# A change to a kernel

A Trainium2 kernel in Tile. Each change is traced through the code before it is run; then its result is given, and at the end why.

## The inputs

From the reference program:

~~~python
D_MODEL = 2048
BATCH = 1
SEQ = 256
DEPTH = 1
D_MIX = D_MODEL
D_SSD = D_MIX // 2
SSD_HEAD_DIM = 64
SSD_HEADS = D_SSD // SSD_HEAD_DIM
SSD_GROUPS = 2
SSD_HEADS_PER_GROUP = SSD_HEADS // SSD_GROUPS
SSD_STATE = 128
SSD_CONV = 5
SSD_CHUNK = 128
SSD_CONV_DIM = D_SSD + 2 * SSD_GROUPS * SSD_STATE
D_POOL = D_MIX - D_SSD
POOL_WINDOWS = (2, 4, 8, 16)
POOL_GROUPS = len(POOL_WINDOWS)
POOL_GROUP_DIM = D_POOL // POOL_GROUPS
D_IN_PROJ = D_SSD + SSD_CONV_DIM + 2 * SSD_HEADS + D_POOL
D_FF = 5632
FFN_CONV = 3
D_PLE = 256
EPS = 1e-6
kernel_name = "hybrid_ssd_pool_convglu_encoder_block"
F32 = jnp.float32
_drawn_inputs = setup_inputs
def setup_inputs(seed: int = 0) -> dict:
    key = jax.random.key(seed)
    ks = jax.random.split(key, 24)
    nrm = lambda k, shape, s: jax.random.normal(k, shape, F32) * s
    gain = lambda k: 1.0 + 0.02 * jax.random.normal(k, (DEPTH, D_MODEL), F32)
    dt0 = jnp.exp(jax.random.uniform(ks[6], (DEPTH, 2, SSD_HEADS), F32,
                                     np.log(1e-3).astype(np.float32), np.log(1e-1).astype(np.float32)))
    dt_bias = dt0 + jnp.log(-jnp.expm1(-dt0))
    return {
        "x": jax.random.normal(ks[0], (BATCH, SEQ, D_MODEL), F32),
        "p": jax.random.normal(ks[1], (DEPTH, BATCH, SEQ, D_PLE), F32),
        "mix_norm_pre": gain(ks[2]),
        "mix_norm_post": gain(ks[3]),
        "w_in": nrm(ks[4], (DEPTH, D_MODEL, D_IN_PROJ), D_MODEL ** -0.5),
        "ssd_conv_w": nrm(ks[5], (DEPTH, SSD_CONV, SSD_CONV_DIM), SSD_CONV ** -0.5),
        "ssd_conv_b": nrm(ks[7], (DEPTH, SSD_CONV_DIM), 0.02),
        "ssd_dt_bias": dt_bias,
        "ssd_a_log": jnp.log(jax.random.uniform(ks[8], (DEPTH, 2, SSD_HEADS), F32, 1.0, 16.0)),
        "ssd_d": 1.0 + 0.1 * jax.random.normal(ks[9], (DEPTH, SSD_HEADS), F32),
        "ssd_norm": 1.0 + 0.02 * jax.random.normal(ks[10], (DEPTH, D_SSD), F32),
        "pool_w": nrm(ks[11], (DEPTH, POOL_GROUPS, POOL_GROUP_DIM, POOL_GROUP_DIM), POOL_GROUP_DIM ** -0.5),
        "pool_scale": 1.0 + 0.1 * jax.random.normal(ks[12], (DEPTH, D_POOL), F32),
        "w_out": nrm(ks[13], (DEPTH, D_MIX, D_MODEL), D_MIX ** -0.5),
        "ffn_norm_pre": gain(ks[14]),
        "ffn_norm_post": gain(ks[15]),
        "w_ffn_up": nrm(ks[16], (DEPTH, D_MODEL, 2 * D_FF), D_MODEL ** -0.5),
        "ffn_conv_w": nrm(ks[17], (DEPTH, FFN_CONV, D_FF), FFN_CONV ** -0.5),
        "ffn_conv_b": nrm(ks[18], (DEPTH, D_FF), 0.02),
        "w_ffn_down": nrm(ks[19], (DEPTH, D_FF, D_MODEL), D_FF ** -0.5),
        "ple_norm_pre": gain(ks[20]),
        "w_ple_gate": nrm(ks[21], (DEPTH, D_MODEL, D_MODEL), D_MODEL ** -0.5),
        "w_ple": nrm(ks[22], (DEPTH, D_PLE, D_MODEL), D_PLE ** -0.5),
        "ple_norm_post": gain(ks[23]),
    }
def setup_inputs(seed=0):
    import zlib
    import numpy as np
    out = dict(_drawn_inputs(seed))
    spreads = {}
    factors = {'mix_norm_pre': 2.885,
     'mix_norm_post': 4.029,
     'ssd_conv_b': 3.502,
     'ssd_norm': 5.457,
     'ffn_norm_pre': 3.78,
     'ffn_norm_post': 18.029,
     'ffn_conv_b': 5.53,
     'ple_norm_pre': 32.761,
     'ple_norm_post': 91.025,
     'ssd_d': 25.444}
    for name, (base, spread) in spreads.items():
        noise = np.random.default_rng([zlib.crc32(name.encode()), seed]).standard_normal(out[name].shape)
        drawn = base * np.exp(spread * noise) if base else spread * noise
        out[name] = __import__('jax').numpy.asarray(drawn.astype(out[name].dtype))
    for name, factor in factors.items():
        out[name] = (out[name] * factor).astype(out[name].dtype)
    return out
~~~

## The kernel

This version passes the check below.

~~~python
from contextlib import ExitStack, nullcontext
import numpy as np
import concourse.bacc as bacc
import concourse.bass as bass
import concourse.tile as tile
from concourse import mybir
from concourse.bass_utils import run_bass_kernel_spmd
from concourse.masks import make_identity
F32 = mybir.dt.float32
F32R = mybir.dt.float32r
AF = mybir.ActivationFunctionType
ALU = mybir.AluOpType
P = 128
L = 256
D = 2048
NK = D // P
DSSD = 1024
H = 16
DFF = 5632
NF = DFF // P
DPLE = 256
WINDOWS = (2, 4, 8, 16)
EPS = 1e-6
NAMES = [
    "x", "p", "mix_norm_pre", "mix_norm_post", "w_in", "ssd_conv_w", "ssd_conv_b", "ssd_dt_bias",
    "ssd_a_log", "ssd_d", "ssd_norm", "pool_w", "pool_scale", "w_out", "ffn_norm_pre",
    "ffn_norm_post", "w_ffn_up", "ffn_conv_w", "ffn_conv_b", "w_ffn_down", "ple_norm_pre",
    "w_ple_gate", "w_ple", "ple_norm_post",
]
V_MIX, V_SCW, V_SCB, V_SN, V_PS, V_FN = 0, 16, 76, 88, 96, 104
V_FCW, V_PN, V_FCB, V_N = 120, 252, 268, 312
def pool_matrix():
    m = np.zeros((len(WINDOWS), L, L), np.float32)
    for gi, k in enumerate(WINDOWS):
        for t in range(L):
            lo, hi = max(t - k // 2, 0), min(t + (k - k // 2), L)
            m[gi, lo:hi, t] = np.float32(1.0) / np.float32(hi - lo)
            m[gi, t, t] -= 1.0
    return m
def build(nc, a, out, tap=None):
    x, p = a["x"][0], a["p"][0, 0]
    w_in, w_out, w_up = a["w_in"][0], a["w_out"][0], a["w_ffn_up"][0]
    w_down, w_gate, w_ple = a["w_ffn_down"][0], a["w_ple_gate"][0], a["w_ple"][0]
    out = out[0]
    tap = tap or (lambda n, ap: None)
    def rows(ap):
        return ap.rearrange("(n p) -> n p", p=P)
    with tile.TileContext(nc) as tc, \
            tc.tile_pool(name="const", bufs=1) as cp, \
            tc.tile_pool(name="weights", bufs=1) as wp, \
            tc.tile_pool(name="pages", bufs=1) as gp, \
            tc.tile_pool(name="small", bufs=1) as sp, \
            ExitStack() as early, \
            tc.tile_pool(name="pmain", bufs=6, space=bass.MemoryType.PSUM) as pm, \
            tc.tile_pool(name="pmisc", bufs=2, space=bass.MemoryType.PSUM) as pc:
        def ins(r):
            return getattr(r, "ins", r)
        def page(name, dtype=F32):
            return gp.tile([P, 2048], dtype, tag="pg", bufs=13, name=name)
        def mid(name, dtype=F32):
            return gp.tile([P, 1024], dtype, tag="mid", bufs=3, name=name)
        def tiny(name, n=2):
            return sp.tile([P, n], F32, tag="tiny", bufs=40, name=name)
        def main(name):
            return [pm.tile([P, 512], F32, tag="main", name=f"{name}_{i}") for i in range(2)]
        def misc(name):
            return pc.tile([P, 512], F32, tag="misc", name=name)
        def mm(o, lhsT, rhs, start, stop):
            nc.tensor.matmul(o, lhsT, rhs, start=start, stop=stop, skip_group_check=True)
        ep = early.enter_context(tc.tile_pool(name="early", bufs=1))
        mhalf = cp.tile([P, 4], F32, name="mhalf")
        nc.gpsimd.memset(mhalf, -0.5)
        ident = cp.tile([P, P], F32, name="ident")
        make_identity(nc, ident)
        nc.scalar.activation(tiny("tables", 1), mhalf[:, 0:1], AF.Exp)
        acc, acc2 = [main(f"dtu{t}") for t in range(2)], main("dtu2")
        warm = acc2[1]
        for i in range(9):
            nc.tensor.transpose(warm[:, :P], ident, ident)
        xt = [page(f"x{t}") for t in range(2)]
        vrow = page("vrow")
        vr = vrow[:, :4 * P].rearrange("p (c f) -> p c f", c=4)
        def vload(eng, ch, r0, src, n):
            eng.dma_start(vr[r0:r0 + n, ch, :], src)
        vload(nc.scalar, 0, 0, rows(a["mix_norm_pre"][0]), 16)
        last = {}
        def load(dst, src, ahead=False):
            with tc.issue_after(last["dma"]) if last and not ahead else nullcontext():
                return ins(nc.sync.dma_start(dst, src))
        def xload(c):
            for t in range(2):
                last["dma"] = load(xt[t][:, c * 512:(c + 1) * 512], x[t * P:(t + 1) * P, c * 512:(c + 1) * 512])
        xload(0)
        vload(nc.gpsimd, 3, 0, a["ssd_conv_w"][0].rearrange("j (n p) -> (j n) p", p=P), 60)
        vload(nc.gpsimd, 3, 60, rows(a["ssd_conv_b"][0]), 12)
        vload(nc.gpsimd, 3, 72, rows(a["ssd_norm"][0]), 8)
        vload(nc.gpsimd, 3, 80, rows(a["pool_scale"][0]), 8)
        vload(nc.gpsimd, 3, 88, rows(a["ffn_norm_pre"][0]), 16)
        vload(nc.gpsimd, 1, 0, a["ffn_conv_w"][0, 0:2].rearrange("j (n p) -> (j n) p", p=P), 88)
        vload(nc.gpsimd, 2, 0, rows(a["ffn_conv_w"][0, 2]), 44)
        vload(nc.gpsimd, 2, 44, rows(a["ple_norm_pre"][0]), 16)
        vload(nc.gpsimd, 2, 60, rows(a["ffn_conv_b"][0]), 44)
        mask = ep.tile([P, 4, P], F32, name="mask")
        nc.gpsimd.dma_start(mask, a["masks"].rearrange("m p f -> p m f"))
        vt = cp.tile([P, V_N], F32, name="vt")
        dtb = ep.tile([P, 32], F32, name="dtb")
        alog = ep.tile([P, 32], F32, name="alog")
        dsk = ep.tile([P, H], F32, name="dsk")
        nc.gpsimd.dma_start(dtb, a["ssd_dt_bias"][0].rearrange("d h -> (d h)").partition_broadcast(P))
        nc.gpsimd.dma_start(alog, a["ssd_a_log"][0].rearrange("d h -> (d h)").partition_broadcast(P))
        nc.gpsimd.dma_start(dsk, a["ssd_d"][0].partition_broadcast(P))
        def vec(i):
            return vt[:, i:i + 1]
        def vturn(ch, c0, n):
            vps = misc(f"vps{ch}")
            nc.tensor.transpose(vps[:, :n], vr[:n, ch, :], ident[:n, :n])
            nc.vector.tensor_copy(vt[:, c0:c0 + n], vps[:, :n])
        vturn(0, 0, 16)
        def split(name, src, nel):
            hi = wp.tile([P, 1056], F32R, tag="whi", bufs=5, name=f"{name}h")
            lo = wp.tile([P, 1056], F32R, tag="wlo", bufs=5, name=f"{name}l")
            last["act"] = ins(nc.scalar.copy(hi[:, :nel], src))
            last["dve"] = ins(nc.vector.tensor_sub(lo[:, :nel], src, hi[:, :nel].bitcast(F32)))
            return hi, lo
        def raw(name, src, a_, b_):
            r = wp.tile([P, 2048], F32, tag="raw", bufs=3, name=name)
            last["dma"] = load(r[:, :a_ * b_].rearrange("p (a b) -> p a b", a=a_), src, True)
            return r
        class Panel:
            def __init__(self, name, nk=NK):
                self.hi = [page(f"{name}h{i}", F32R) for i in range(0, nk, 8)]
                self.lo = [page(f"{name}l{i}", F32R) for i in range(0, nk, 8)]
            def __call__(self, k):
                s = slice((k % 8) * L, (k % 8 + 1) * L)
                return self.hi[k // 8][:, s], self.lo[k // 8][:, s]
        def put(dst, src, scale):
            hi, lo = dst
            return (ins(nc.scalar.activation(hi, src, AF.Identity, scale=scale)),
                    ins(nc.vector.scalar_tensor_tensor(lo, src, scale, hi.bitcast(F32),
                                                       op0=ALU.mult, op1=ALU.subtract)))
        work = []
        def aside():
            for job in (work.pop(0) if work else ()):
                job()
        def token_major(name, w, c0, ks, get, acc, tail=1):
            group, nu = [], len(ks) // 2
            for u in range(nu):
                k0 = ks[2 * u]
                r = raw(f"{name}r{k0}", w[k0 * P:(k0 + 2) * P, c0:c0 + 1024]
                        .rearrange("(k p) c -> p k c", p=P), 2, 1024)
                for j in range(2):
                    group.append((k0 + j, *split(f"{name}{k0}_{j}", r[:, j * 1024:(j + 1) * 1024], 1024)))
                if nu - tail <= u < nu - 1:
                    continue
                order = [(t, n, g, q) for t in range(2) for n in range(2) for g in group for q in range(3)] \
                    if u == nu - 1 else \
                    [(t, n, g, q) for g in group for t in range(2) for q in range(3) for n in range(2)]
                for t, n, (k, wh, wl), q in order:
                    xh, xl = (v[:, t * P:(t + 1) * P] for v in get(k))
                    xx, ww = ((xh, wh), (xh, wl), (xl, wh))[q]
                    mm(acc[t][n], xx, ww[:, n * 512:(n + 1) * 512],
                       k == ks[0] and q == 0, k == ks[-1] and q == 2)
                group = []
                aside()
        def feature_major(name, w, c0, get, acc):
            for u in range(4):
                r = raw(f"{name}r{u}", w[u * 512:(u + 1) * 512, c0:c0 + 512]
                        .rearrange("(k p) c -> p k c", p=P), 4, 512)
                for j in range(2):
                    wh, wl = split(f"{name}{u}_{j}", r[:, j * 1024:(j + 1) * 1024], 1024)
                    for kk in range(2):
                        k = 4 * u + 2 * j + kk
                        xh, xl = get(k)
                        for f in range(4):
                            s = slice(kk * 512 + f * P, kk * 512 + (f + 1) * P)
                            for q, (ww, xx) in enumerate(((wh, xh), (wh, xl), (wl, xh))):
                                mm(acc[f // 2][:, f % 2 * L:(f % 2 + 1) * L], ww[:, s], xx,
                                   k == 0 and q == 0 and f % 2 == 0, k == NK - 1 and q == 2)
                aside()
        def rms(name, parts, scale, n=1):
            base = EPS
            for i, q in enumerate(parts):
                m = tiny(f"{name}m{i}", n)
                nc.gpsimd.tensor_scalar(m, q, scale, base, op0=ALU.mult, op1=ALU.add)
                base = m
            r = tiny(f"{name}r", n)
            nc.gpsimd.tensor_tensor(r, m, mhalf[:, :n], op=ALU.pow)
            return r
        def panel_chunk(name, pan, src, vcol, c):
            first = None
            for k in (4 * c, 4 * c + 2):
                ps = misc(f"{name}t{k}")
                for j in range(2):
                    for t in range(2):
                        nc.tensor.transpose(ps[:, (2 * j + t) * P:(2 * j + t + 1) * P],
                                            src[t][:, (k + j) * P:(k + j + 1) * P], ident)
                for j in range(2):
                    done = put(pan(k + j), ps[:, j * L:(j + 1) * L], vec(vcol + k + j))
                    first = first or done
            return first
        def row_rstd(name, src):
            r = []
            for t in range(2):
                q = tiny(f"{name}q{t}", 1)
                junk = page(f"{name}j{t}")
                nc.scalar.activation(junk, src[t], AF.Square, accum_out=q)
                r.append(rms(f"{name}{t}", [q], 1.0 / D))
            return r
        def along_tokens(name, r):
            rb = sp.tile([P, L], F32, tag="rb", bufs=1, name=name)
            ps = misc(f"{name}p")
            for t in range(2):
                w = mid(f"{name}w{t}")
                nc.vector.tensor_copy(w[:, :P], r[t][:, 0:1].to_broadcast([P, P]))
                mm(ps[:, t * P:(t + 1) * P], w[:, :P], ident, True, True)
            nc.vector.tensor_copy(rb, ps[:, :L])
            return rb
        def times_rows(name, acc, rb):
            o = mid(name)
            for i in range(2):
                nc.vector.tensor_tensor(o[:, i * 512:(i + 1) * 512].rearrange("p (f t) -> p f t", f=2),
                                        acc[i].rearrange("p (f t) -> p f t", f=2),
                                        rb.unsqueeze(1).to_broadcast([P, 2, L]), op=ALU.mult)
            return o
        def conv(name, acc, taps, wcol, wstep, bcol):
            cv = mid(name)
            half = taps // 2
            for f in range(4):
                o, i = cv[:, f * L:(f + 1) * L], acc[:, f * L:(f + 1) * L]
                nc.scalar.activation(o, i, AF.Identity, bias=vec(bcol + f), scale=vec(wcol + half * wstep + f))
                for j in range(taps):
                    d = j - half
                    if d == 0:
                        continue
                    lo, hi = max(0, -d), L - max(0, d)
                    nc.vector.scalar_tensor_tensor(o[:, lo:hi], i[:, lo + d:hi + d], vec(wcol + j * wstep + f),
                                                   o[:, lo:hi], op0=ALU.mult, op1=ALU.add)
            return cv
        hn = Panel("hn")
        front = panel_chunk("hn", hn, xt, V_MIX, 0)
        for i in range(9):
            nc.tensor.transpose(warm[:, :P], xt[1][:, 384:512], ident)
        c_dt = DSSD + 1536
        for u in range(0, NK, 2):
            if u % 4 == 0 and u:
                panel_chunk("hn", hn, xt, V_MIX, u // 4)
            r = [wp.tile([P, 2048], F32, tag="raw", bufs=3, name=f"dtur{u}"), page(f"dtur{u + 1}")]
            for j in range(2):
                last["dma"] = load(r[j][:, :1056], w_in[(u + j) * P:(u + j + 1) * P, c_dt:c_dt + 1056])
            if u % 4 == 0 and u < 12:
                xload(u // 4 + 1)
            for j in range(2):
                k = u + j
                with tc.issue_after(front[0]), tc.issue_after(front[1]):
                    wh, wl = split(f"dtu{k}", r[j][:, :1056], 1056)
                if k == 8:
                    half = last["act"], last["dve"]
                for t in range(2):
                    xh, xl = (v[:, t * P:(t + 1) * P] for v in hn(k))
                    for q, (xx, ww) in enumerate(((xh, wh), (xh, wl), (xl, wh))):
                        for n in range(3):
                            o = acc2[t][:, :352] if n == 2 else acc[t][n][:, :352]
                            mm(o, xx, ww[:, n * 352:(n + 1) * 352], k == 0 and q == 0, k == NK - 1 and q == 2)
        with tc.issue_after(half[0]), tc.issue_after(half[1]):
            rx = row_rstd("rx", xt)
            vturn(3, 16, 104)
            vturn(1, 120, 88)
            vturn(2, 208, 104)
            m_gt, m_lt = (ep.tile([P, P], F32R, name=n) for n in ("m_gt", "m_lt"))
            nc.vector.tensor_copy(m_gt, mask[:, 2, :])
            nc.vector.tensor_copy(m_lt, mask[:, 3, :])
            aneg = ep.tile([P, 32], F32, name="aneg")
            nc.scalar.activation(aneg, alog, AF.Exp)
            nc.gpsimd.tensor_scalar(aneg, aneg, -1.0, None, op0=ALU.mult)
            pt = page("pt")
            nc.gpsimd.dma_start(pt[:, :512].rearrange("p (t c) -> p t c", t=2), p.rearrange("(t p) c -> p t c", p=P))
            pth = cp.tile([P, 2, L], F32R, name="pth")
            ptl = cp.tile([P, 2, L], F32R, name="ptl")
            ps = misc("ptp")
            for k in range(2):
                for t in range(2):
                    nc.tensor.transpose(ps[:, (2 * k + t) * P:(2 * k + t + 1) * P],
                                        pt[:, t * 256 + k * P:t * 256 + (k + 1) * P], ident)
            pflat = ps.rearrange("p (k t) -> p k t", k=2)
            nc.scalar.copy(pth, pflat)
            nc.vector.tensor_sub(ptl, pflat, pth.bitcast(F32))
        pmat = page("pmat")
        load(pmat.rearrange("p (g s t) -> p g s t", g=4, s=2),
             a["pool_matrix"].rearrange("g (s p) t -> p g s t", p=P))
        poolw = page("poolw")
        load(poolw.rearrange("p (g c d) -> p g c d", g=4, c=2),
             a["pool_w"][0].rearrange("g (c p) d -> p g c d", p=P))
        dt = ep.tile([P, 2, 32], F32, name="dt")
        ut = page("u")
        for t in range(2):
            nc.vector.scalar_tensor_tensor(dt[:, t, :], acc[t][0][:, :32], rx[t], dtb, op0=ALU.mult, op1=ALU.add)
            nc.scalar.activation(ut[:, t * 1024:t * 1024 + 320], acc[t][0][:, 32:352], AF.Identity, scale=rx[t])
            nc.vector.tensor_scalar(ut[:, t * 1024 + 320:t * 1024 + 672], acc[t][1][:, :352], rx[t], None,
                                    op0=ALU.mult)
            nc.scalar.activation(ut[:, t * 1024 + 672:(t + 1) * 1024], acc2[t][:, :352], AF.Identity, scale=rx[t])
        rxb = along_tokens("rxb", rx)
        dtf = dt.rearrange("p t h -> p (t h)")
        e1, e2, e3 = (ep.tile([P, 64], F32, name=f"sp{i}") for i in range(3))
        nc.vector.tensor_scalar(e1, dtf, -1.0, None, op0=ALU.mult)
        nc.vector.tensor_tensor(e1, e1, dtf, op=ALU.min)
        nc.scalar.activation(e1, e1, AF.Exp)
        nc.vector.tensor_scalar(e2, e1, 2.0, None, op0=ALU.add)
        nc.vector.reciprocal(e2, e2)
        nc.vector.tensor_mul(e1, e1, e2)
        nc.vector.tensor_mul(e2, e1, e1)
        nc.vector.tensor_scalar(e3, e2, 1.0 / 15.0, None, op0=ALU.mult)
        for c in (13, 11, 9, 7, 5, 3):
            nc.vector.scalar_tensor_tensor(e3, e3, 1.0 / c, e2, op0=ALU.add, op1=ALU.mult)
        nc.vector.scalar_tensor_tensor(e3, e3, 1.0, e1, op0=ALU.add, op1=ALU.mult)
        nc.vector.tensor_scalar(e3, e3, 2.0, None, op0=ALU.mult)
        nc.vector.scalar_tensor_tensor(dtf, dtf, 0.0, e3, op0=ALU.max, op1=ALU.add)
        tap("dt", dtf)
        da = ep.tile([P, 2, 32], F32, name="da")
        dah = ep.tile([P, 2, 32], F32R, name="dah")
        dal = ep.tile([P, 2, 32], F32, name="dal")
        nc.vector.tensor_tensor(da, dt, aneg.unsqueeze(1).to_broadcast([P, 2, 32]), op=ALU.mult)
        nc.vector.tensor_copy(dah, da)
        nc.vector.tensor_sub(dal, da, dah.bitcast(F32))
        dec = ep.tile([P, 4, H], F32, name="dec")
        def decays():
            dps = misc("dps")
            for i, (m, t, d) in enumerate(((2, 0, 0), (3, 1, 1), (0, 1, 0), (1, 0, 1))):
                mm(dps[:, i * H:(i + 1) * H], mask[:, m, :], da[:, t, d * H:(d + 1) * H], True, True)
            nc.scalar.activation(dec.rearrange("p a h -> p (a h)"), dps[:, :64], AF.Exp)
            for d in range(2):
                nc.gpsimd.tensor_mul(dec[:, d, :], dec[:, d, :], dt[:, d, d * H:(d + 1) * H])
        ee = [page(f"E{t}") for t in range(2)]
        steps = {}
        def seg_prep(i):
            t, q = divmod(i, 4)
            ap_ = page(f"ap{i}", F32R).rearrange("p (a h l) -> p a h l", a=4, h=4)
            for j in range(4):
                d, src = j // 2, (dah.bitcast(F32), dal)[j % 2]
                hs = slice(d * H + 4 * q, d * H + 4 * q + 4)
                nc.gpsimd.tensor_tensor(ap_[:, j], src[:, t, hs].unsqueeze(2).to_broadcast([P, 4, P]),
                                        mask[:, d, :].unsqueeze(1).to_broadcast([P, 4, P]), op=ALU.mult)
            steps[i] = ap_
        def seg(i):
            t, q = divmod(i, 4)
            sps, ap_ = misc(f"seg{i}"), steps.pop(i)
            for j in range(4):
                mm(sps, (m_gt, m_lt)[j // 2], ap_[:, j].rearrange("p h l -> p (h l)"), j == 0, j == 3)
            nc.scalar.activation(ee[t][:, q * 512:(q + 1) * 512], sps, AF.Exp)
        cat = Panel.__new__(Panel)
        cat.hi, cat.lo = [None, page("cath1", F32R)], [None, page("catl1", F32R)]
        mixt = page("mixt")
        def pool_mix(g):
            ps = misc(f"mx{g}")
            for c in range(2):
                for s, (t0, t1) in enumerate(((0, P + 8), (P - 8, L))):
                    mm(ps[:, c * L + t0:c * L + t1],
                       ut[:, s * 1024 + g * 256 + c * P:s * 1024 + g * 256 + (c + 1) * P],
                       pmat[:, (2 * g + s) * L + t0:(2 * g + s) * L + t1], s == 0, s == 1)
            nc.vector.tensor_copy(mixt[:, g * 512:(g + 1) * 512], ps)
        def pool_map(g):
            ps = misc(f"pw{g}")
            for d in range(2):
                for c in range(2):
                    mm(ps[:, d * L:(d + 1) * L], poolw[:, (2 * g + c) * 256 + d * P:(2 * g + c) * 256 + (d + 1) * P],
                       mixt[:, (2 * g + c) * L:(2 * g + c + 1) * L], c == 0, c == 1)
            for d in range(2):
                put(cat(8 + 2 * g + d), ps[:, d * L:(d + 1) * L], vec(V_PS + 2 * g + d))
        cbm = page("cbm")[:, :1536].rearrange("p (m g s l) -> p m g s l", m=3, g=2, s=2)
        xs = page("xs")
        def cb(cv, g):
            ps = misc(f"cb{g}")
            for s in range(2):
                mm(ps[:, s * L:(s + 1) * L], cv[:, g * L + s * P:g * L + (s + 1) * P],
                   cv[:, (2 + g) * L:(3 + g) * L], True, True)
            for s in range(2):
                dg = ps[:, s * L + s * P:s * L + (s + 1) * P]
                og = ps[:, s * L + (1 - s) * P:s * L + (2 - s) * P]
                for d in range(2):
                    nc.vector.scalar_tensor_tensor(cbm[:, d, g, s, :], dg, 0.25, mask[:, d, :],
                                                   op0=ALU.mult, op1=ALU.mult)
                nc.scalar.activation(cbm[:, 2, g, s, :], og, AF.Copy, scale=0.25)
        def xs_turn(cv, slab):
            for t in range(2):
                ps = misc(f"xt{slab}{t}")
                for f in range(4):
                    nc.tensor.transpose(ps[:, f * P:(f + 1) * P], cv[:, f * L + t * P:f * L + (t + 1) * P], ident)
                nc.scalar.activation(xs[:, t * 1024 + slab * 512:t * 1024 + (slab + 1) * 512], ps, AF.Copy, scale=0.5)
        def xbc(slab):
            acc = main(f"xbc{slab}")
            feature_major(f"xb{slab}", w_in, DSSD + slab * 512, hn, acc)
            sc = times_rows(f"xr{slab}", acc, rxb)
            cv = conv(f"cv{slab}", sc, 5, V_SCW + 4 * slab, 12, V_SCB + 4 * slab)
            th = mid(f"th{slab}")
            nc.scalar.activation(th, cv, AF.Tanh, scale=0.5)
            nc.vector.scalar_tensor_tensor(cv, th, 1.0, cv, op0=ALU.add, op1=ALU.mult)
            return cv
        def weigh(t, g):
            w = mid(f"w{t}{g}")
            nc.gpsimd.tensor_tensor(w.rearrange("p (h l) -> p h l", h=8),
                                    cbm[:, 1, g, t, :].unsqueeze(1).to_broadcast([P, 8, P]),
                                    dt[:, t, H + 8 * g:H + 8 * g + 8].unsqueeze(2).to_broadcast([P, 8, P]),
                                    op=ALU.mult)
            for h in range(8):
                nc.vector.scalar_tensor_tensor(w[:, h * P:(h + 1) * P], cbm[:, 0, g, t, :],
                                               dt[:, t, 8 * g + h:8 * g + h + 1], w[:, h * P:(h + 1) * P],
                                               op0=ALU.mult, op1=ALU.add)
            es = ee[t][:, g * 1024:(g + 1) * 1024]
            nc.vector.tensor_mul(es, es, w)
        def by_head(ap_, n=H):
            return ap_.rearrange("p (h c) -> p h c", h=n)
        def far(t):
            xd[t] = page(f"xd{t}")[:, :1024]
            nc.gpsimd.tensor_tensor(by_head(xd[t]), by_head(xs[:, t * 1024:(t + 1) * 1024]),
                                    dec[:, t, :].unsqueeze(2).to_broadcast([P, H, 64]), op=ALU.mult)
        def skip(t):
            nc.gpsimd.tensor_tensor(by_head(y[:, t * 1024:(t + 1) * 1024]), by_head(xs[:, t * 1024:(t + 1) * 1024]),
                                    dsk.unsqueeze(2).to_broadcast([P, H, 64]), op=ALU.mult)
        def mix(t, g):
            c0 = t * 1024 + g * 512
            s = 1 - t
            po = misc(f"yo{t}{g}")
            mm(po, cbm[:, 2, g, s, :], xd[s][:, g * 512:(g + 1) * 512], True, True)
            tm = mid(f"ym{t}{g}")[:, :512]
            nc.vector.tensor_tensor(by_head(tm, 8), by_head(po, 8),
                                    dec[:, 2 + s, 8 * g:8 * g + 8].unsqueeze(2).to_broadcast([P, 8, 64]), op=ALU.mult)
            nc.gpsimd.tensor_add(y[:, c0:c0 + 512], y[:, c0:c0 + 512], tm)
            pd = misc(f"yd{t}{g}")
            for h in range(8):
                mm(pd[:, h * 64:(h + 1) * 64], ee[t][:, (8 * g + h) * P:(8 * g + h + 1) * P],
                   xs[:, c0 + h * 64:c0 + (h + 1) * 64], True, True)
            nc.vector.tensor_add(y[:, c0:c0 + 512], y[:, c0:c0 + 512], pd)
        def job(f, *args):
            return lambda: f(*args)
        xd = {}
        work.extend([
            [job(seg_prep, 0)],
            [job(seg_prep, 1), job(pool_mix, 0), job(pool_mix, 1)],
            [job(seg_prep, 2), job(pool_mix, 2), job(pool_mix, 3), job(decays)],
            [job(seg_prep, 3), job(seg, 0)],
        ])
        bc = xbc(2)
        work.extend([
            [job(seg_prep, 4), job(seg, 1), job(pool_map, 0), job(pool_map, 1)],
            [job(seg_prep, 5), job(seg, 2), job(cb, bc, 0), job(cb, bc, 1)],
            [job(seg_prep, 6), job(seg, 3), job(pool_map, 2), job(pool_map, 3)],
            [job(seg_prep, 7), job(seg, 4), job(weigh, 0, 0)],
        ])
        xa = xbc(0)
        work.extend([
            [job(seg, 5), job(weigh, 0, 1)],
            [job(seg, 6), job(xs_turn, xa, 0)],
            [job(seg, 7), job(weigh, 1, 0)],
            [job(weigh, 1, 1)],
        ])
        xb = xbc(1)
        y = page("y")
        work.extend([
            [],
            [],
            [],
            [job(xs_turn, xb, 1)],
            [job(far, 1), job(skip, 0), job(far, 0), job(skip, 1)],
            [job(mix, 0, 0)],
            [job(mix, 0, 1), job(mix, 1, 0)],
            [job(mix, 1, 1)],
        ])
        zacc = [main(f"z{t}") for t in range(2)]
        token_major("z", w_in, 0, list(range(NK)), hn, zacc)
        assert not work
        zt = page("zt")
        rz = [tiny(f"rz{t}", 3) for t in range(2)]
        for t in range(2):
            nc.gpsimd.tensor_scalar(rz[t][:, 0:1], rx[t], 0.5, None, op0=ALU.mult)
            nc.gpsimd.tensor_mul(rz[t][:, 1:2], rz[t][:, 0:1], rz[t][:, 0:1])
            nc.gpsimd.tensor_scalar(rz[t][:, 1:2], rz[t][:, 1:2], 2.0 / DSSD, None, op0=ALU.mult)
            zs = zt[:, t * 1024:(t + 1) * 1024]
            ys = y[:, t * 1024:(t + 1) * 1024]
            ss = tiny(f"ss{t}")
            for g in range(2):
                yg = ys[:, g * 512:(g + 1) * 512]
                zg = zs[:, g * 512:(g + 1) * 512]
                nc.scalar.activation(zg, zacc[t][g], AF.Tanh, scale=rz[t][:, 0:1])
                nc.vector.scalar_tensor_tensor(zg, zg, 1.0, zacc[t][g], op0=ALU.add, op1=ALU.mult)
                nc.vector.tensor_mul(yg, yg, zg)
                nc.scalar.activation(zg, yg, AF.Square, accum_out=ss[:, g:g + 1])
            r = rms(f"yn{t}", [ss], rz[t][:, 1:2], n=2)
            nc.gpsimd.tensor_scalar(r, r, rz[t][:, 0:1], None, op0=ALU.mult)
            for g in range(2):
                yg = ys[:, g * 512:(g + 1) * 512]
                nc.vector.tensor_scalar(yg, yg, r[:, g:g + 1], None, op0=ALU.mult)
        cat.hi[0], cat.lo[0] = page("cath0", F32R), page("catl0", F32R)
        def y_turn(k):
            ps = misc(f"yt{k}")
            for j in range(2):
                for t in range(2):
                    nc.tensor.transpose(ps[:, (2 * j + t) * P:(2 * j + t + 1) * P],
                                        y[:, t * 1024 + (k + j) * P:t * 1024 + (k + j + 1) * P], ident)
            for j in range(2):
                put(cat(k + j), ps[:, j * L:(j + 1) * L], vec(V_SN + k + j))
        work.extend([[], [], [job(y_turn, 0), job(y_turn, 2)], [job(y_turn, 4), job(y_turn, 6)]])
        def gload(name, src):
            g = cp.tile([P, D], F32, tag="gain", name=name)
            load(g, src.partition_broadcast(P))
            return g
        def sublayer(name, w, ks, get, gain, h, vnext):
            mg = [page(f"{name}m{t}") for t in range(2)]
            sq = [[], []]
            for half in range(2):
                acc = [main(f"{name}a{half}{t}") for t in range(2)]
                token_major(f"{name}{half}", w, half * 1024, ks, get, acc)
                for t in range(2):
                    for n in range(2):
                        q = tiny(f"{name}q{t}{half}{n}", 1)
                        junk = sp.tile([P, 512], F32, tag="junk", bufs=1, name=f"{name}j{t}{half}{n}")
                        c = slice(half * 1024 + n * 512, half * 1024 + (n + 1) * 512)
                        b = acc[t][n]
                        nc.scalar.activation(junk, b, AF.Square, accum_out=q)
                        nc.vector.tensor_mul(mg[t][:, c], b, gain[:, c])
                        sq[t].append(q)
            r = [rms(f"{name}{t}", sq[t], 1.0 / D) for t in range(2)]
            pan = Panel(f"{name}x")
            for c in range(4):
                s = slice(c * 512, (c + 1) * 512)
                for t in range(2):
                    nc.vector.scalar_tensor_tensor(h[t][:, s], mg[t][:, s], r[t], h[t][:, s],
                                                   op0=ALU.mult, op1=ALU.add)
                panel_chunk(f"{name}x", pan, h, vnext, c)
            return pan
        def ple(half):
            pl = page(f"pl{half}")
            acc = [main(f"ple{half}{t}") for t in range(2)]
            token_major(f"ple{half}", w_ple, half * 1024, [0, 1], lambda k: (pth[:, k, :], ptl[:, k, :]), acc)
            for t in range(2):
                for n in range(2):
                    nc.scalar.activation(pl[:, t * 1024 + n * 512:t * 1024 + (n + 1) * 512], acc[t][n],
                                         AF.Copy, scale=0.5)
            return pl
        early.close()
        lp = early.enter_context(tc.tile_pool(name="late", bufs=1))
        h = [page(f"h{t}") for t in range(2)]
        for t in range(2):
            load(h[t], x[t * P:(t + 1) * P, :])
        hf = sublayer("wo", w_out, list(range(8, 16)) + list(range(8)), cat, gload("gmix", a["mix_norm_post"][0]), h,
                      V_FN)
        tap("h1", h[0])
        pl = [ple(0)]
        rf = row_rstd("rf", h)
        rfb = along_tokens("rfb", rf)
        hid = [page(f"hid{i}") for i in range(6)]
        for s in range(DFF // 512):
            ga, va = main(f"ga{s}"), main(f"va{s}")
            feature_major(f"ug{s}", w_up, s * 512, hf, ga)
            sc = times_rows(f"gr{s}", ga, rfb)
            cv = conv(f"fc{s}", sc, 3, V_FCW + 4 * s, NF, V_FCB + 4 * s)
            nc.scalar.activation(cv, cv, AF.Gelu_apprx_tanh)
            nc.gpsimd.tensor_tensor(cv.rearrange("p (f t) -> p f t", f=4), cv.rearrange("p (f t) -> p f t", f=4),
                                    rfb.unsqueeze(1).to_broadcast([P, 4, L]), op=ALU.mult)
            feature_major(f"uv{s}", w_up, DFF + s * 512, hf, va)
            for i in range(2):
                c0 = (s % 2) * 1024 + i * 512
                nc.vector.tensor_mul(hid[s // 2][:, c0:c0 + 512], cv[:, i * 512:(i + 1) * 512], va[i])
        tap("hid0", hid[0])
        cur = {}
        def get_hid(k):
            if k % 2 == 0:
                t = lp.tile([P, 1024], F32R, tag="hs", bufs=2, name=f"hs{k}")
                src = hid[k // 8][:, (k % 8) * L:(k % 8 + 2) * L]
                nc.scalar.copy(t[:, :512], src)
                nc.vector.tensor_sub(t[:, 512:], src, t[:, :512].bitcast(F32))
                cur["t"] = t
            o = (k % 2) * L
            return cur["t"][:, o:o + L], cur["t"][:, 512 + o:512 + o + L]
        hcache = {}
        def hid_get(k):
            if k not in hcache:
                hcache.clear()
                k0 = k - k % 2
                hcache[k0], hcache[k0 + 1] = get_hid(k0), get_hid(k0 + 1)
            return hcache[k]
        hp = sublayer("dn", w_down, list(range(NF)), hid_get, gload("gffn", a["ffn_norm_post"][0]), h, V_PN)
        tap("h2", h[0])
        pl.append(ple(1))
        rp = row_rstd("rp", h)
        rh = [tiny(f"rh{t}", 1) for t in range(2)]
        for t in range(2):
            nc.gpsimd.tensor_scalar(rh[t], rp[t], 0.5, None, op0=ALU.mult)
        gple = gload("gple", a["ple_norm_post"][0])
        vg = [page(f"vg{t}") for t in range(2)]
        sq = [[], []]
        ro = {}
        def finish(t, cs):
            if t not in ro:
                ro[t] = rms(f"go{t}", sq[t], 1.0 / D)
            r = ro[t]
            for c in cs:
                s = slice(c * 512, (c + 1) * 512)
                if c == 2:
                    nc.scalar.activation(vg[t][:, s], vg[t][:, s], AF.Identity, scale=r)
                    nc.gpsimd.tensor_add(vg[t][:, s], vg[t][:, s], h[t][:, s])
                else:
                    nc.vector.scalar_tensor_tensor(vg[t][:, s], vg[t][:, s], r, h[t][:, s],
                                                   op0=ALU.mult, op1=ALU.add)
                nc.sync.dma_start(out[t * P:(t + 1) * P, s], vg[t][:, s])
        for half in range(2):
            acc = [main(f"gt{half}{t}") for t in range(2)]
            token_major(f"gt{half}", w_gate, half * 1024, list(range(NK)), hp, acc, 1 + half)
            for t in range(2):
                for n in range(2):
                    c = slice(half * 1024 + n * 512, half * 1024 + (n + 1) * 512)
                    th = mid(f"gth{half}{t}{n}")
                    v = th[:, :512]
                    nc.scalar.activation(v, acc[t][n], AF.Tanh, scale=rh[t])
                    nc.vector.scalar_tensor_tensor(v, v, 1.0, pl[half][:, t * 1024 + n * 512:t * 1024 + (n + 1) * 512],
                                                   op0=ALU.add, op1=ALU.mult)
                    q = tiny(f"gq{t}{half}{n}", 1)
                    nc.scalar.activation(th[:, 512:], v, AF.Square, accum_out=q)
                    nc.vector.tensor_mul(vg[t][:, c], v, gple[:, c])
                    sq[t].append(q)
                    if half == 1 and (t, n) == (1, 0):
                        finish(0, (3,))
                if half == 1:
                    finish(t, (0, 1, 2) if t == 0 else (0, 2, 1, 3))
def constants():
    j = np.arange(P)[:, None]
    l = np.arange(P)[None, :]
    masks = np.stack([j <= l, j >= l, j > l, j < l]).astype(np.float32)
    return {"masks": masks, "pool_matrix": pool_matrix()}
def kernel(**inputs):
    nc = bacc.Bacc("TRN2", target_bir_lowering=False, num_devices=1)
    arrays = {n: np.ascontiguousarray(inputs[n]) for n in NAMES}
    arrays.update(constants())
    aps = {n: nc.dram_tensor(n, v.shape, mybir.dt.from_np(v.dtype), kind="ExternalInput").ap()
           for n, v in arrays.items()}
    out = nc.dram_tensor("out", (1, L, D), F32, kind="ExternalOutput").ap()
    build(nc, aps, out)
    r = run_bass_kernel_spmd(nc, [arrays], core_ids=[0])
    return r.results[0]["out"]
~~~

## The check

Each version is built for the chip and then run in the instruction-level simulator with its race detector on. The run must end, and the outputs must be finite and agree with the reference within bounds. A version can fail by a data race, a semaphore race, a deadlock, NaN or inf, wrong values, a read of memory that it has not written, or a refusal by the build. The simulator fills memory that was never written with NaN and refuses most reads of bytes that still belong to an earlier tile. Tile gives a tile its slot at its first write; tiles of one tag take their slots in the order in which the code first writes them, while other ready work may be reordered; a deadlock over slots is found when the kernel is built. The race detector takes semaphore waits and drains, with what follows from them, as order. Queue order serves between TensorE's matmuls and transposes, except in the row-tile case below; on another engine it does not order a compute instruction's write after an earlier compute instruction's read, whatever the distance. It also counts as data races, when nothing orders them, two engines on one PSUM bank and 32-partition quadrant, reads included; two matmuls from different row tiles of one tiling mode into one bank and quadrant; and two Pool instructions in which different Q7 cores both read or both write the same 16 partitions, the cores being counted from each operand's start partition. A wait on an engine's compute instruction covers its earlier compute instructions. Most reads of SBUF or PSUM bytes last written under another tensor's name are refused, padding included.

## Change 1, to the kernel above

~~~diff
--- before.py
+++ after.py
@@ -87,10 +87,10 @@
         def load(dst, src, ahead=False):
             with tc.issue_after(last["dma"]) if last and not ahead else nullcontext():
                 return ins(nc.sync.dma_start(dst, src))
-        def xload(c):
+        def xload(c0, c1):
             for t in range(2):
-                last["dma"] = load(xt[t][:, c * 512:(c + 1) * 512], x[t * P:(t + 1) * P, c * 512:(c + 1) * 512])
-        xload(0)
+                last["dma"] = load(xt[t][:, c0:c1], x[t * P:(t + 1) * P, c0:c1])
+        xload(0, 256)
         vload(nc.gpsimd, 3, 0, a["ssd_conv_w"][0].rearrange("j (n p) -> (j n) p", p=P), 60)
         vload(nc.gpsimd, 3, 60, rows(a["ssd_conv_b"][0]), 12)
         vload(nc.gpsimd, 3, 72, rows(a["ssd_norm"][0]), 8)
@@ -239,7 +239,7 @@
         hn = Panel("hn")
         front = panel_chunk("hn", hn, xt, V_MIX, 0)
         for i in range(9):
-            nc.tensor.transpose(warm[:, :P], xt[1][:, 384:512], ident)
+            nc.tensor.transpose(warm[:, :P], xt[1][:, 128:256], ident)
         c_dt = DSSD + 1536
         for u in range(0, NK, 2):
             if u % 4 == 0 and u:
@@ -247,8 +247,10 @@
             r = [wp.tile([P, 2048], F32, tag="raw", bufs=3, name=f"dtur{u}"), page(f"dtur{u + 1}")]
             for j in range(2):
                 last["dma"] = load(r[j][:, :1056], w_in[(u + j) * P:(u + j + 1) * P, c_dt:c_dt + 1056])
+                if u + j == 0:
+                    xload(256, 512)
             if u % 4 == 0 and u < 12:
-                xload(u // 4 + 1)
+                xload((u + 4) * P, (u + 8) * P)
             for j in range(2):
                 k = u + j
                 with tc.issue_after(front[0]), tc.issue_after(front[1]):
@@ -619,7 +621,7 @@
                     if half == 1 and (t, n) == (1, 0):
                         finish(0, (3,))
                 if half == 1:
-                    finish(t, (0, 1, 2) if t == 0 else (0, 2, 1, 3))
+                    finish(t, (0, 1, 2) if t == 0 else (0, 1, 2, 3))
 def constants():
     j = np.arange(P)[:, None]
     l = np.arange(P)[None, :]
~~~

### Trace

1. The diff, hunk by hunk.
 - `xload(c)` becomes `xload(c0, c1)`, which loads columns c0:c1 of both `xt` pages. The call before the `vload` group shrinks from columns 0:512 to `xload(0, 256)`.
 - The nine second warm-up transposes read `xt[1][:, 128:256]` in place of `384:512`. They write `warm`, which is `acc2[1]`, one PSUM bank.
 - In the dtu loop, `xload(256, 512)` is added after the load of `r[0]`, when `u + j == 0`.
 - The later call becomes `xload((u + 4) * P, (u + 8) * P)`.
 - In the tail, `finish(1, ...)` takes the chunks in the order 0, 1, 2, 3 in place of 0, 2, 1, 3.
 - No new tile, tag, semaphore or pool appears.

2. Coverage of the columns of `xt[t]`.
 - The first call writes 0:256 and the trip u=0, j=0 writes 256:512.
 - Then the later call runs at u=0 with (512, 1024), at u=4 with (1024, 1536) and at u=8 with (1536, 2048). At u=12 the test `u < 12` is false.
 - The union is 0:2048 with no gap and no overlap, so every byte is written at some point. Coverage closes on those numbers; the order in which the code places the writes is a separate question.

3. The shapes of the new loads. For (0, 256), `xt[t][:, 0:256]` is [128, 256] fp32 and the source `x[t * P:(t + 1) * P, 0:256]` is [128, 256] fp32. The later loads are [128, 512] on both sides, as the old ones were. All are plain copies on the sync queue with dtypes equal on both sides, which the Trainium skill's DMA page allows for a hardware-generated descriptor. Legal.

4. Which columns are read before the loop? Between the first `xload` and the loop stand `front = panel_chunk("hn", hn, xt, V_MIX, 0)` and the warm-up transposes.
 - The warm-up reads 128:256 of `xt[1]`, inside the 0:256 already written. That hunk is sound: it was moved so as not to need columns 384:512.
 - `panel_chunk` with c=0 runs `for k in (4 * c, 4 * c + 2)`, so k=0 and k=2, with j=0 and 1. It transposes `src[t][:, (k + j) * P:(k + j + 1) * P]`.
 - For k=0 the columns are 0:128 and 128:256: written by `xload(0, 256)`.
 - For k=2 the columns are 256:384 and 384:512, for t=0 and t=1. The only writer of those columns is `xload(256, 512)`, and that call stands later in the code, inside the loop.

5. Can the tracking of dependences turn that order round? Dependences are drawn from each tile's access history as instructions are traced. When the transposes of k=2 are traced, `xt[t]` has a write of 0:256 only, so there is no earlier write of 256:512 for the read to depend on. When `xload(256, 512)` is traced, it finds the transposes as earlier readers of those bytes, so the DMA is made to wait for them: a write after a read. The load is therefore pushed behind the very transposes that need it. Every legal schedule has the read first.

6. What do those bytes hold? `xt[0]` and `xt[1]` are the first two tiles of tag `pg` in the `pages` pool. The tag has 13 slots, so they take fresh slots and no earlier tile owned those bytes. Columns 256:512 are 1024 bytes per partition in each page, never written and holding the simulator's NaN fill. The transposes for k=2 thus read memory that was never written.

7. Where the data would go next.
 - `ps` of `hnt2` takes the transposed blocks, and `put(pan(2), ...)` and `put(pan(3), ...)` copy them into `hn`.
 - The dtu matmuls at k=2 and k=3 add them into all six accumulators, so `dt`, `ut` and everything after would be NaN.
 - Nothing rewrites `hn` panels 2 and 3 later: the calls inside the loop use chunk numbers `u // 4` of 1, 2 and 3, which cover k = 4 to 15. So the late load is never used for the panel. `row_rstd` reads the loaded columns afterwards, correctly, but the panel is already spoiled.

8. Could the new position make a deadlock instead? `xload(256, 512)` waits for the k=2 transposes and, by `issue_after`, for the issue of the load of `r[0]` on the same queue. Those transposes need `ident`, a `misc` bank and no new DMA. `front` is the first `put` pair, of k=0, which needs only columns 0:256 and `vt` column 0. Both `raw` and `pg` slots at u=0 are fresh: x0, x1, vrow, four hn pages and `dtur1` make eight of 13. No cycle forms.

9. A race on the same bytes? The later DMA writes after the transposes have read, with a wait generated between them on the tracked write after read. The accesses are ordered, only in the wrong order, so the detector has nothing to report there.

10. The tail hunk. `finish(1, (0, 1, 2, 3))` touches four disjoint slices of `vg[1]`. Chunk 2 uses ScalarE then Pool; the others use VectorE; each store depends on its own slice. Reordering slices 1 and 2 alters no value and adds no access. Sound.

11. Weighing. The tail, the later loads and the warm-up hold. The one fault is certain on every schedule: the k=2 half of the first `panel_chunk` reads columns 256:512 of `xt` before the code writes them. It is met in the first transposes of the kernel's real data, ahead of any output. NaN further on would be its consequence; the first thing met is the read of never-written memory. The forecast is a failure by that read, with a NaN report as the neighbouring form.

Verdict before the run: it reads memory that it has not written, or goes out of bounds (chance of passing: 2 in 100).

### Result

The version produced NaN or inf.

~~~text
NonfiniteError: hnt2_140 has 32768 nan elements, 100%
~~~

## Trying a fix

Step 4 found it: the k=2 transposes precede `xload(256, 512)`. They fill `hnt2`; 32768 is 128 x 256, likely one `put` operand. A repair must trace that half after its load. Splitting the chunk keeps the narrow first load and the `r[0]` load ahead.

~~~diff
--- before.py
+++ after.py
@@ -187,7 +187,7 @@
             nc.gpsimd.tensor_tensor(r, m, mhalf[:, :n], op=ALU.pow)
             return r
-        def panel_chunk(name, pan, src, vcol, c):
+        def panel_chunk(name, pan, src, vcol, c, part=(0, 2)):
             first = None
-            for k in (4 * c, 4 * c + 2):
+            for k in [4 * c + i for i in part]:
                 ps = misc(f"{name}t{k}")
                 for j in range(2):
@@ -238,5 +238,5 @@
             return cv
         hn = Panel("hn")
-        front = panel_chunk("hn", hn, xt, V_MIX, 0)
+        front = panel_chunk("hn", hn, xt, V_MIX, 0, (0,))
         for i in range(9):
             nc.tensor.transpose(warm[:, :P], xt[1][:, 128:256], ident)
@@ -250,4 +250,5 @@
                 if u + j == 0:
                     xload(256, 512)
+                    panel_chunk("hn", hn, xt, V_MIX, 0, (2,))
             if u % 4 == 0 and u < 12:
                 xload((u + 4) * P, (u + 8) * P)
~~~

The first half reads columns 0:256 only, and the second is traced after 256:512 is loaded and before the matmuls of k=2 read the panel. `front` is still the k=0 pair. `misc` tiles keep their order, `pg` still has eight of 13 slots used at u=0, and later chunks keep both halves. The remaining risk is an unseen effect of the schedule moving the transposes past the warm-up, which looks small. Chance of passing: 94 in 100.

The patched version passed the check.

The pass confirms the cure: the k=2 half now reads `xt` after its load, though no chip ran the patched version. It gives up the place of those transposes ahead of the warm-up. Moving `xload(256, 512)` before `front` would also cure it, but would lose its place behind `r[0]`. No run tested the other hunks alone. The forecast's "eight of 13 slots" is false: six by first write.

## Why change 1 failed

The deciding rule is that a read depends only on writes traced before it; it comes from Tile's access tracking, and the NaN fill comes from the check. Before the change `xload(0)` wrote columns 0:512 ahead of these transposes.

A chip (not run) would be harmed: it would transpose leftover bytes into `hn`, and nothing rewrites those blocks.

The trace in hindsight. The forecast had the right cause, but not the reported form: step 11 put the unwritten read first, "with a NaN report as the neighbouring form", and the message is `NonfiniteError`. Steps 4 to 6 decided the cause. Step 3's "The later loads are [128, 512] on both sides" holds for the call in `u % 4 == 0 and u < 12` only, and is false of `xload(256, 512)`, which is [128, 256]; the shapes still match. Step 6's "are the first two tiles of tag `pg`" holds for the order of the `page` calls, but is false by first write, which gives the slots: `vrow` comes first, through `vload(nc.scalar, 0, 0, ...)`, so `xt` follows; the slots are fresh all the same. Step 8 miscounts by the same rule: the second `hi` and `lo` pages of `hn` are first written at k=8, so six of 13 slots are taken at u=0, not eight; the failing version was built and run, so its conclusion on slots stands. That run stopped before the tail. The patched version passed with the tail hunk of step 10 in it, but has the load ahead of the read, so it says nothing of step 9.

To carry over. When a load is split and part of it moved later, list the columns every earlier reader takes, over all trips of its loop, and check that their writer stands before it in the code, since a later one is ordered behind the read.
